# A change to a kernel

A Trainium2 kernel in raw Bass. Each change is traced through the code before it is run; then its result is given, and at the end why.

## The inputs

From the reference program:

~~~python
D_MODEL = 2048
BATCH = 1
SEQ = 512
DEPTH = 1
PLE_DIM = 256
D_CONV = D_MODEL // 2
CONV_K = 3
D_REC = D_MODEL // 2
HG_HEAD_DIM = 128
HG_HEADS = D_REC // HG_HEAD_DIM
HG_VDIM = D_REC // HG_HEADS
CHUNK = 64
EPS = 1e-6
LB_FLOOR = 1e-30
IN_SPLITS = [D_CONV, D_CONV, D_CONV, D_CONV,
             D_REC, D_REC, D_REC, D_REC,
             D_MODEL, D_MODEL]
IN_COLS = sum(IN_SPLITS)
ATTN_WIDTH = D_MODEL // 2
HEAD_DIM_ATTN = 128
N_HEADS_ATTN = ATTN_WIDTH // HEAD_DIM_ATTN
DILATION_PATTERNS = ((128, 1), (512, 4), (2048, 16))
RET_WIDTH = D_MODEL // 2
N_HEADS_RET = 4
RET_V_DIM = RET_WIDTH // N_HEADS_RET
RET_QK_DIM = RET_V_DIM // 2
RET_CHUNK = 128
MIX_WIDTH = ATTN_WIDTH + RET_WIDTH
IN_SPLIT_SIZES = (ATTN_WIDTH, ATTN_WIDTH, ATTN_WIDTH, ATTN_WIDTH,
                  N_HEADS_RET * RET_QK_DIM, N_HEADS_RET * RET_QK_DIM, RET_WIDTH, RET_WIDTH)
IN_PROJ_WIDTH = sum(IN_SPLIT_SIZES)
NORM_EPS = 1e-6
MASK_VALUE = -1e30
_drawn_inputs = setup_inputs
def setup_inputs(seed=0):
    out = dict(first_inputs(seed))
    for name, value in second_inputs(seed + 1).items():
        if name != "x":
            out[name + "_2"] = value
    return out
def setup_inputs(seed=0):
    import zlib
    import numpy as np
    out = dict(_drawn_inputs(seed))
    spreads = {}
    factors = {'norm_mix_g': 3.964,
     'hg_norm_g': 8.0,
     'ple_norm_g': 8.0,
     'final_norm_g': 2.703,
     'norm_gain_2': 8.0,
     'b_ada_2': 3.572,
     'final_gain_2': 2.844}
    for name, (base, spread) in spreads.items():
        noise = np.random.default_rng([zlib.crc32(name.encode()), seed]).standard_normal(out[name].shape)
        drawn = base * np.exp(spread * noise) if base else spread * noise
        out[name] = __import__('jax').numpy.asarray(drawn.astype(out[name].dtype))
    for name, factor in factors.items():
        out[name] = (out[name] * factor).astype(out[name].dtype)
    return out
~~~

## The kernel

This version passes the check below. Parts that the changes do not touch are left out, as marked.

~~~python
from collections import deque
import numpy as np
import concourse.bass as bass
from concourse import mybir
F32 = mybir.dt.float32
F32R = mybir.dt.float32r
F16 = mybir.dt.float16
U16 = mybir.dt.uint16
ALU = mybir.AluOpType
ACT = mybir.ActivationFunctionType
S = 512
D = 2048
# ... lines 13 to 17 left out
SIG = "sigmoid_and_others"
NRAW, NSPL = 4, 3
AHEAD = 2
NDENSE = 6
# ... lines 22 to 24 left out
for _n, _w in [("mix_g", 16), ("conv", 24), ("lb", 8), ("hg_g", 8), ("ple_g", 16), ("fin_g", 16),
               ("ng", 16), ("b_ada", 48), ("fg2", 16)]:
# ... lines 27 to 29 left out
class Signal:
    def __init__(self, nc, name, by=1):
        self.sem, self.by, self.n, self.at = nc.alloc_semaphore(name), by, 0, {}
    def step(self, *events):
        self.n += self.by
        for e in events:
            assert e not in self.at, e
            self.at[e] = self.n
        return self.by
class Engine:
    def __init__(self, e):
        self.e, self.met, self.table = e, {}, None
    def wait_ge(self, signal, value):
        if self.met.get(signal, 0) < value:
            self.e.wait_ge(signal.sem, value)
            self.met[signal] = value
    def use(self, table):
        if table != self.table:
            self.e.preload_act_table_set(table)
            self.table = table
# ... lines 50 to 79 left out
def idle(n):
    for _ in range(n):
        yield
class Turns:
    def __init__(self):
        self.chores, self.specials, self.pace, self.owed = deque(), deque(), 1.0, 0.0
# ... lines 86 to 104 left out
        self.part, self.n = part, 0
# ... lines 106 to 110 left out
def _plan():
    cg, bg, xa, za, q, fl, iv, og = [1024 * i for i in range(8)]
    ga, gb = 8192, 10240
    def add(name, w, row0, nk, col0):
        GROUPS.append((name, w, row0, nk, col0))
    for half in range(2):
        for name, c in (("fl", fl), ("q", q), ("iv", iv), ("cg", cg), ("xa", xa), ("bg", bg), ("za", za)):
            add((name, half), "w_in", 0, 16, c + 512 * half)
    for half in range(2):
# ... lines 120 to 127 left out
    for g in range(4):
        add(("gate", g), "w_gate", 0, 16, 512 * g)
# ... lines 130 to 137 left out
_plan()
NK = {name: nk for name, _, _, nk, _ in GROUPS}
FIRST = {}
UNITS = []
# ... lines 142 to 148 stand in the diff
KEPT = range(FIRST["out", 3], FIRST["out", 3] + NKEPT)
LASTU = range(FIRST["out", 3], len(UNITS))
KORDER = list(range(8, 16)) + list(range(8))
SEVEN = range(FIRST["ga", 0], FIRST["wa", 0])
PRODUCTS = ("11", "12", "s2", "s3", "s1", "s4", "22")
SLOT = {"11": 0, "12": 1, "22": 2, "s3": 3, "s1": 4, "s2": 5, "s4": 6}
FIRST_HALF, SECOND_HALF = slice(0, 256), slice(256, 512)
NADA = 7
YPLACE = [j // 2 + 4 * (j % 2) for j in range(8)]
ADA_ZONES = (28, 98)
SQUARES_AFTER = {112: (1, 4), 140: (4, 8), 168: (8, 12)}
def hi_upto(n, k):
    if n < 2:
        return k + 1
    return min(n + AHEAD if n or k else 0, len(UNITS) - 1) + 1
def lo_upto(n, k):
    return hi_upto(n, k) if n < 2 else min(hi_upto(n, k), n + AHEAD + k % 2)
def load_upto(n, k):
    return min(lo_upto(n, k) + NRAW, len(UNITS))
def feed_upto(k, nk, ahead):
    return min((k if k < 2 else k - k % 2 + 1) + 1 + ahead, nk)
def build(nc, xT, pT, vec, logits, cst, masks, ident, w_in, w_a, w_b, w_o, w_gate, w_proj,
          w_ada, crow, w_in2, w_out2, fg2row, out):
    weights = {"w_in": w_in, "w_a": w_a, "w_b": w_b, "w_o": w_o, "w_gate": w_gate, "w_proj": w_proj,
               "w_in2": w_in2, "w_out2": w_out2}
    T, A, V, G, Y = (Engine(e) for e in (nc.tensor, nc.scalar, nc.vector, nc.gpsimd, nc.sync))
    base = 16512
    def sb(name, shape, dt, at):
        return nc.alloc_sbuf_tensor_at(name, [128] + shape, dt, offset=base + at)
    RAW = sb("RAW", [NRAW, 2, 512], F32, 0)
    WH = sb("WH", [NSPL, 2, 512], F32R, 16384)
    WL = sb("WL", [NSPL, 2, 512], F32R, 28672)
    XH = sb("XH", [16, 512], F32R, 40960)
    XL = sb("XL", [16, 512], F32R, 73728)
    C0 = 106496
    ONES_R = sb("ONES_R", [128], F32R, C0)
    ONES = ONES_R[:, :].bitcast(F32)
    ONE0 = sb("ONE0", [128], F32, 73728 + 10 * 2048)
    IDN = sb("IDN", [128], F32, C0 + 512)
    MASK = sb("MASK", [8, 128], U16, C0 + 1024)
    VV = sb("V", [NVEC], F32, C0 + 3072)
    MOD = sb("MOD", [48], F32, C0 + 3072 + 4 * NVEC)
    SM = sb("SM", [96], F32, C0 + 3264 + 4 * NVEC)
    LOGI = sb("LOGI", [8], F32, C0 + 3648 + 4 * NVEC)
    W0 = C0 + 3680 + 4 * NVEC
# ... lines 194 to 200 left out
        return KEPT_L[:, m - KEPT[0]] if m in KEPT else WL[:, m % NSPL]
    WH7 = [sb(f"WH7_{u}", [7, 256], F32R, at) for u, at in enumerate((W0 + 80896, W0 + 24576, 16384))]
    WL7 = [sb(f"WL7_{u}", [7, 256], F32R, at) for u, at in enumerate((W0 + 92160, W0 + 73728, 23552))]
    SUMS = [sb(f"SUMS{u}", [4, 256], F32, at) for u, at in enumerate((W0 + 88064, 30720))]
    HF = [sb(f"HF{u}", [6, 256], F32, at) for u, at in enumerate((W0 + 81920, W0 + 24576))]
    T2 = sb("T2", [8, 256], F32, W0 + 73728)
    TXH = sb("TXH", [3, 8, 256], F32R, W0)
    TXL = sb("TXL", [3, 8, 256], F32R, W0 + 49152)
    OUT7 = [sb(f"OUT7_{u}", [4, 512], F32, W0 + 32768 + 8192 * u) for u in range(2)]
# ... lines 210 to 215 stand in the diff
        if m in SEVEN:
            n = m - SEVEN[0]
            if n < 2:
                return [(xlo, ("t2", 7))]
            return [(dense, ("unit", m - 3 if n > 2 else SEVEN[0] - 1))]
        if m - SEVEN[-1] in (1, 2, 3):
            return [(dense, ("unit", SEVEN[-2])), (lo, SEVEN[-1])]
        if m in KEPT:
            return [(xlo, ("y", KORDER[-1])), (side, ("ao", 7))]
        if m in LASTU:
            return [(dense, ("unit", KEPT[0] - 1))]
        return [(dense, ("unit", m - NSPL))] * (m >= NSPL)
# ... lines 228 to 234 left out
    bank = [nc.alloc_psum_tensor(f"bank{i}", [128, 512], F32) for i in range(8)]
    dense = Signal(nc, "dense_matmuls")
    side = Signal(nc, "side_matmuls")
    hi = Signal(nc, "weights_hi")
    lo = Signal(nc, "weights_lo")
    xhi = Signal(nc, "operand_hi")
    xlo = Signal(nc, "operand_lo")
    ev_a = Signal(nc, "bank_read_by_act")
    ev_d = Signal(nc, "bank_read_by_dve")
# ... lines 244 to 246 left out
    raw = [Signal(nc, f"raw{i}", 16) for i in range(NRAW)]
# ... lines 248 to 263 left out
    held = {b: None for b in range(8)}
    banks = {}
    shared = [False]
    def take(n, low, high):
        got = [b for b in age if shared[0] or low <= b < high][:n]
        for b in got:
            age.remove(b)
            age.append(b)
        return got
    def special_bank(key, by, event):
        b = take(1, NDENSE, 8)[0]
        banks[key] = b
        was, held[b] = held[b], (by, event)
        return bank[b], was
    def free_by(name):
        return ev_a if name[0] in ("iv", "cg", "proj", "gate", "kr", "vr", "qa", "ka", "va") else ev_d
    pe_turns, act_turns, dve_turns, sp_turns = Turns(), Turns(), Turns(), Turns()
    def pe_dense(name, xh, xl, ready, swap=False, kmap=None, fed=False, cols=slice(0, 512)):
        nk = NK[name]
        mine = take(4, 0, NDENSE)
        banks[name] = mine
        gone = [held[b] for b in mine]
        for i, b in enumerate(mine):
            held[b] = (free_by(name), (name, i))
        for k in range(nk):
# ... lines 289 to 296 left out
            for q, i, parts in work:
# ... lines 298 to 306 left out
                for j in parts:
# ... lines 308 to 318 left out
                    ins = nc.tensor.matmul(bank[b][:, cols], l, r[:, cols], start=first, stop=final)
                    done = [(name, i)] * (j == 2 and q == nk - 1)
# ... lines 321 to 326 left out
    made = {"hi": 0, "lo": 0, "load": 0}
    def act_dense(name, feed=None, ahead=2):
        for k in range(NK[name]):
            n = FIRST[name] + k // 2
            while made["hi"] < hi_upto(n, k):
                m = made["hi"]
                made["hi"] += 1
                if m == 0:
                    yield from feed.upto(1)
                    A.wait_ge(ld["w0"], (yield ld["w0"], 0))
                    nc.scalar.copy(WH[:, 0, 0], RAW[:, 0, 0]).then_inc(hi.sem, hi.step("first"))
                    A.wait_ge(raw[0], (yield raw[0], 0))
                    nc.scalar.copy(WH[:, 0, 1], RAW[:, 0, 1]).then_inc(hi.sem, hi.step(0))
                    continue
                A.wait_ge(raw[m % NRAW], (yield raw[m % NRAW], m))
                for signal, event in split_free(m):
                    A.wait_ge(signal, (yield signal, event))
# ... lines 344 to 350 stand in the diff
                    A.wait_ge(dve, (yield dve, ("gated_weights", m)))
                nc.scalar.copy(high_of(m), RAW[:, m % NRAW]).then_inc(hi.sem, hi.step(m))
            if feed:
                yield from feed.upto(feed_upto(k, NK[name], ahead))
# ... lines 355 to 360 stand in the diff
            while made["lo"] < lo_upto(n, k):
                m = made["lo"]
                made["lo"] += 1
                if m == 0:
                    yield from feed.upto(1)
                    for k2, event in ((0, "first"), (1, 0)):
                        V.wait_ge(hi, (yield hi, event))
                        nc.vector.tensor_tensor(WL[:, 0, k2], RAW[:, 0, k2], WH[:, 0, k2].bitcast(F32), ALU.subtract
                                                ).then_inc(lo.sem, lo.step(event))
                    continue
                if m in SEVEN:
# ... lines 372 to 379 stand in the diff
                    nc.vector.tensor_tensor(WL7[u][:, 0:3], raw_blocks(m)[:, 0:3], WH7[u][:, 0:3].bitcast(F32),
                                            ALU.subtract).then_inc(lo.sem, lo.step(("plain", m)))
                    V.wait_ge(hi, (yield hi, m))
                    nc.vector.tensor_tensor(WL7[u][:, 3:7], sums_of(m)[:, :, :], WH7[u][:, 3:7].bitcast(F32),
                                            ALU.subtract).then_inc(lo.sem, lo.step(m))
                    continue
# ... lines 386 to 388 left out
                nc.vector.tensor_tensor(low_of(m), RAW[:, m % NRAW], high_of(m).bitcast(F32),
                                        ALU.subtract).then_inc(lo.sem, lo.step(m))
                if m + 1 in LASTU:
                    V.wait_ge(raw[(m + 1) % NRAW], (yield raw[(m + 1) % NRAW], m + 1))
                    V.wait_ge(ld["gate"], (yield ld["gate"], 1))
                    nc.vector.tensor_tensor(RAW[:, (m + 1) % NRAW], RAW[:, (m + 1) % NRAW], GB[:, :], ALU.mult
                                            ).then_inc(dve.sem, dve.step(("gated_weights", m + 1)))
                if 0 <= m - FIRST["qr", 0] < 8:
                    yield from shift_dve(m)
            if feed:
                yield from feed.upto(feed_upto(k, NK[name], ahead))
# ... lines 400 to 405 stand in the diff
            row, col = RAW[:, m % NRAW, k2], MOD[:, k:k + 1]
            if k == 0:
                V.wait_ge(dve, (yield dve, "mod"))
                nc.vector.tensor_scalar(BQ[:, :], row, col, None, ALU.mult).then_inc(dve.sem, dve.step(("bq", 0)))
            else:
                V.wait_ge(dve, (yield dve, ("bq", k - 1)))
                nc.vector.scalar_tensor_tensor(out=BQ[:, :], in0=row, scalar=col, in1=BQ[:, :], op0=ALU.mult,
                                               op1=ALU.add).then_inc(dve.sem, dve.step(("bq", k)))
    def load_unit():
        m = made["load"]
        made["load"] += 1
        w, row, col = UNITS[m]
        if m >= NRAW:
            Y.wait_ge(lo, (yield lo, m - NRAW))
            if 0 <= m - NRAW - FIRST["qr", 0] < 8:
# ... lines 421 to 430 stand in the diff
                          ).then_inc(raw[m % NRAW].sem, raw[m % NRAW].step(m))
    def sp_dense(name):
        for k in range(NK[name]):
            n = FIRST[name] + k // 2
            while made["load"] < load_upto(n, k):
                yield from load_unit()
# ... lines 437 to 488 stand in the diff
                                ).then_inc(ev_d.sem, ev_d.step(at["s2"]))
        nc.vector.tensor_tensor(quarter(out, 0, 0), quarter(out, 0, 0), product["12"], ALU.add
                                ).then_inc(ev_d.sem, ev_d.step(at["12"]))
# ... lines 492 to 498 stand in the diff
        nc.vector.tensor_tensor(quarter(out, 1, 1), quarter(out, 1, 0), product["s1"], ALU.add
                                ).then_inc(ev_d.sem, ev_d.step(at["s1"]))
        V.wait_ge(dense, (yield dense, at["s4"]))
        nc.vector.tensor_tensor(quarter(out, 0, 1), product["s4"], quarter(out, 0, 1), ALU.subtract
                                ).then_inc(ev_d.sem, ev_d.step(at["s4"]))
# ... lines 504 to 529 stand in the diff
        V.wait_ge(dve, (yield dve, ("o", 7)))
        V.wait_ge(o_turned, (yield o_turned, 7))
        V.wait_ge(o_turned2, (yield o_turned2, 7))
        def split(k):
            if k == 0:
                V.wait_ge(ya_spilled, (yield ya_spilled, 0))
            V.wait_ge(xhi, (yield xhi, ("t", k)))
            nc.vector.tensor_tensor(TXL[:, :, k], HF[k % 2][:, 3:6], TXH[:, :, k].bitcast(F32), ALU.subtract
                                    ).then_inc(xlo.sem, xlo.step(("t", k)))
        def split_second(k):
            V.wait_ge(xhi, (yield xhi, ("t2", k)))
            nc.vector.tensor_tensor(XL[:, k, SECOND_HALF], T2[:, k], XH[:, k, SECOND_HALF].bitcast(F32),
                                    ALU.subtract).then_inc(xlo.sem, xlo.step(("t2", k)))
        for u in range(8):
            t = HF[u % 2]
            if u > 1:
                V.wait_ge(xlo, (yield xlo, ("t", u - 2)))
            nc.vector.tensor_tensor(t[:, 0:4].rearrange("p (a b) c -> p a (b c)", a=2),
                                    XH[:, u:u + 9:8].bitcast(F32), XL[:, u:u + 9:8].bitcast(F32), ALU.add
# ... lines 549 to 554 left out
            nc.vector.tensor_tensor(T2[:, u], t[:, 3], t[:, 4], ALU.subtract).then_inc(dve.sem, dve.step(("t2", u)))
# ... lines 556 to 569 left out
    def token_sums_act():
        yield from idle(7)
        A.wait_ge(dve, (yield dve, ("o", 7)))
        def split_second(k):
            A.wait_ge(dense, (yield dense, ("unit", FIRST["og", 1] + k // 2)))
            nc.scalar.copy(XH[:, k, SECOND_HALF], T2[:, k]).then_inc(xhi.sem, xhi.step(("t2", k)))
        for u in range(8):
# ... lines 577 to 580 left out
            nc.scalar.copy(TXH[:, :, u], HF[u % 2][:, 3:6]).then_inc(xhi.sem, xhi.step(("t", u)))
# ... lines 582 to 586 left out
            yield
        yield from split_second(7)
    def weight_sums_dve(m):
        blocks, sums = raw_blocks(m), sums_of(m)
# ... lines 591 to 608 stand in the diff
            ins.then_inc(side.sem, side.step(event))
    def ones_sum2(out, high, low, event):
        nc.tensor.matmul(out[:, :], ONES_R[:, :], high, start=True, stop=False)
        nc.tensor.matmul(out[:, :], ONES_R[:, :], low, start=False, stop=True
                         ).then_inc(side.sem, side.step(event))
    def rsqrt_act(key, m, y):
        A.use(LNEXP)
# ... lines 616 to 649 left out
    VN = sb("VN", [4, 512], F32, W0 + 24576)
    O = sb("O", [8, 512], F32, W0 + 32768)
    YA = sb("YA", [8, 512], F32, W0 + 49152)
# ... lines 653 to 658 left out
    AT = sb("AT", [512], F32, W0 + 86272)
    KT = sb("KT", [3, 128], F32, W0 + 88320)
    ST = sb("ST", [3, 128], F32, W0 + 89856)
# ... lines 662 to 665 left out
    ATD = AT[:, :].rearrange("p (c x) -> p c x", x=128)
    CH = [slice(128 * c, 128 * c + 128) for c in range(4)]
# ... lines 668 to 672 left out
                                 ).then_inc(xhi.sem, xhi.step(("raw", k)))
# ... lines 674 to 693 left out
                op0=ALU.mult, op1=ALU.subtract).then_inc(xlo.sem, xlo.step(("raw", k)))
# ... lines 695 to 877 left out
    QUERIES = XX[:, 1]
# ... lines 879 to 882 left out
    def hgrn_pe(i, hh):
        half = hh // 4
# ... lines 885 to 902 left out
        def within_tiles(lev, b, at):
            h = 1 << (lev - 1)
            T.wait_ge(dve, (yield dve, ("xl", hh, lev)))
            for n in range(16):
# ... lines 907 to 909 left out
                ins = nc.tensor.matmul(b[y:y + 32, c].rearrange("p (n x) -> p n x", x=h), t,
# ... lines 911 to 919 left out
        def across_halves(b):
            T.wait_ge(dve, (yield dve, ("xl", hh, 7)))
            x = level_rows(7)
            for n in range(8):
                c, p = n // 2, n % 2
                ins = tile_product(b, 64 * (c % 2) + 32 * p, 64 + 64 * (c // 2),
                                   x[:, 64 * n - 32 * p:64 * n - 32 * p + 32], x[:, 128 * c + 64:128 * c + 128])
            return ins
        def chunk_sums(b):
# ... lines 929 to 932 left out
            for c in range(3):
                ins = nc.tensor.matmul(b[:, CH[c]], KT[:, c], VN[:, c, 128 * i:128 * i + 128], start=True, stop=True)
            ins.then_inc(side.sem, side.step(("sums", hh)))
# ... lines 936 to 940 left out
        ins = yield from within_tiles(3, b, 256)
# ... lines 942 to 949 left out
        ins = yield from across_halves(b)
# ... lines 951 to 963 left out
        for c in range(4):
            ins = nc.tensor.matmul(b[:, CH[c]], AT[:, CH[c]], VN[:, c, 128 * i:128 * i + 128],
                                   start=True, stop=c == 0)
            if c:
                ins = nc.tensor.matmul(b[:, CH[c]], QUERIES[:, CH[c]], ST[:, c - 1], start=False, stop=True)
# ... lines 969 to 973 left out
        half = hh // 4
# ... lines 975 to 1023 left out
    def hgrn_dve(i, hh):
        half = hh // 4
        lf, kk, q, r = LF[:, i], KK[:, i], Q[:, i], RR[:, :]
        def take_diagonal():
# ... lines 1028 to 1034 left out
            for y in range(0, 128, 32):
# ... lines 1036 to 1038 left out
                ins = nc.vector.copy_predicated(ATD[rows, :, rows], msk, src)
            ins.then_inc(dve.sem, dve.step(("take", hh, 0)))
        def take_pairs():
# ... lines 1042 to 1044 left out
            for y in range(0, 128, 32):
# ... lines 1046 to 1048 left out
                ins = nc.vector.copy_predicated(ATD[rows, :, y + 1:y + 32:2], msk, src)
            ins.then_inc(dve.sem, dve.step(("take", hh, 1)))
        def take_within(lev):
            h = 1 << (lev - 1)
            at = 256 if lev in (3, 5) else 0
# ... lines 1054 to 1058 left out
                                      ).then_inc(dve.sem, dve.step(("take", hh, lev)))
        def take_across(lev):
# ... lines 1061 to 1064 left out
            for odd in range(2):
                for p in range(2):
                    if lev == 6:
                        y, rows, cols, at = 64 * p + 32 * odd, slice(64 * p, 64 * p + 32), 64 * p + 32, 0
                    else:
                        y, rows, cols, at = 64 * odd + 32 * p, slice(32 * p, 32 * p + 32), 64, 64
                    src = b[y:y + 32, at:at + 2 * w].rearrange("p (c t) -> p c t", c=2)
                    dst = ATD[rows, odd::2, cols:cols + w]
                    ins = nc.vector.tensor_copy(dst, src)
            ins.then_inc(dve.sem, dve.step(("take", hh, lev)))
# ... lines 1075 to 1193 left out
    YH = sb("YH", [8, 512], F32R, W0)
    YL = sb("YL", [8, 512], F32R, W0 + 16384)
# ... lines 1196 to 1204 left out
    gates_dram = nc.dram_tensor("gates_dram", [128, 32, 512], F32, kind="Internal").ap()
# ... lines 1206 to 1252 left out
    def split_act(tag, dst, src, made_by, gone=None, place=None):
        for k in place or range(len(made_by)):
            A.wait_ge(made_by[k][0], (yield made_by[k]))
            if gone:
                A.wait_ge(gone[k][0], (yield gone[k]))
            nc.scalar.copy(dst[:, k], src[:, k]).then_inc(xhi.sem, xhi.step((tag, k)))
            yield
    def split_dve(tag, dst, src, high, n, gone=None, place=None):
        for k in place or range(n):
            V.wait_ge(xhi, (yield xhi, (tag, k)))
            if gone:
                V.wait_ge(gone[k][0], (yield gone[k]))
            nc.vector.tensor_tensor(dst[:, k], src[:, k], high[:, k].bitcast(F32), ALU.subtract
# ... lines 1266 to 1272 stand in the diff
    M_MADE = [(dve, ("m", j)) for j in range(16)]
    def load_c(q):
        nc.gpsimd.dma_start(c_row(q), crow[:, 512 * q:512 * q + 512].partition_broadcast(128)
# ... lines 1276 to 1283 left out
    def load_ada(n):
        if n >= NADA:
            G.wait_ge(dve, (yield dve, ("ada", n - NADA)))
        if n >= ADA_ZONES[0]:
            G.wait_ge(xlo, (yield xlo, ("o", 7)))
        if n >= ADA_ZONES[1]:
            G.wait_ge(dense, (yield dense, (("wa", 3), 3)))
        nc.gpsimd.dma_start(ada_row(n), w_ada[n]).then_inc(ada_loaded(n).sem, ada_loaded(n).step(n))
    def squares_pool(first, last):
# ... lines 1293 to 1364 left out
    BQ = sb("BQ", [512], F32, W0 + 98688)
# ... lines 1366 to 1448 left out
    def rows_of(feed, n):
        for i in range(1, n + 1):
            yield from feed.upto(i)
            yield
# ... lines 1453 to 1472 left out
    YY = sb("Y", [16, 512], F32, W0 + 32768)
# ... lines 1474 to 1482 left out
    KR = [sb("KR0", [4, 512], F32R, W0 + 16384), sb("KR1", [4, 512], F32R, W0)]
    VAR = [sb("VR0", [4, 512], F32R, W0 + 24576), sb("VR1", [4, 512], F32R, W0 + 8192)]
    TR = sb("TR", [4, 512], F32R, W0 + 81408)
# ... lines 1486 to 1537 left out
    def three(b, high, low, right_high, right_low, start=True, stop=True):
        nc.tensor.matmul(b, high, right_high, start=start, stop=False)
        nc.tensor.matmul(b, high, right_low, start=False, stop=False)
        return nc.tensor.matmul(b, low, right_high, start=False, stop=stop)
# ... lines 1542 to 1545 left out
    def retention_pe(r, left):
# ... lines 1547 to 1557 left out
        for u in range(2):
# ... lines 1559 to 1562 left out
            for c in range(4):
                T.wait_ge(act, (yield act, ("rph", r, c)))
                T.wait_ge(dve, (yield dve, ("rpl", r, c)))
                ins = three(b[:, :], TR[:, 2 + u, 128 * c:128 * c + 128],
# ... lines 1567 to 1674 left out
        half, j = h // 4, h % 4
# ... lines 1676 to 1691 left out
    def values_pe(h):
        half, j = h // 4, h % 4
# ... lines 1694 to 1699 left out
        for c in range(4):
            ins = three(b[:, :], KR[half][:, j, 128 * c:128 * c + 128],
# ... lines 1702 to 1763 left out
    def attention_dve(h, left):
# ... lines 1765 to 1779 left out
        def sums(i):
# ... lines 1781 to 1896 left out
        turns = pe_turns
# ... lines 1898 to 1903 left out
        for half in range(2):
# ... lines 1905 to 1942 left out
        for half in range(2):
# ... lines 1944 to 1948 left out
        for half in range(2):
# ... lines 1950 to 1974 left out
    def second_norm_pe():
# ... lines 1976 to 1992 left out
        for i in range(4):
            t = slice(128 * i, 128 * i + 128)
            ins = nc.tensor.matmul(b[:, t], BQ[:, t], ONES, start=True, stop=True)
        ins.then_inc(side.sem, side.step("bias"))
        yield
    def late_dense_pe():
        b, was = special_bank("late", dve, ("o1", 3))
        T.wait_ge(was[0], (yield was))
        for q in range(16):
# ... lines 2002 to 2005 left out
            ins = nc.tensor.matmul(b[:, :], XH[:, kk, LATE], wl, start=False, stop=q == 15)
# ... lines 2007 to 2019 left out
    def late_norm_pe():
# ... lines 2021 to 2025 left out
        for g in range(3):
# ... lines 2027 to 2030 left out
            for n in range(4):
                ins = nc.tensor.transpose(b[:, CH[n]], X3[:, 4 * g + n, LATE], IDN[:, :])
            ins.then_inc(side.sem, side.step(("turned", g)))
    def act_program():
        turns = act_turns
# ... lines 2036 to 2040 left out
        for half in range(2):
# ... lines 2042 to 2059 left out
            for i in range(4):
                A.wait_ge(dense, (yield dense, (("iv", half), i)))
                nc.scalar.copy(VN[:, i], bank[banks["iv", half][i]][:, :]
                               ).then_inc(ev_a.sem, ev_a.step((("iv", half), i)))
# ... lines 2064 to 2066 left out
            for i in range(4):
                A.wait_ge(dense, (yield dense, (("cg", half), i)))
                A.wait_ge(dve, (yield dve, ("lf", half, 3)))
                nc.scalar.copy(CGB[:, i, 2:], bank[banks["cg", half][i]][:, :]
                               ).then_inc(ev_a.sem, ev_a.step((("cg", half), i)))
# ... lines 2072 to 2075 left out
        turns.chores.append(token_sums_act())
        yield from act_dense(("og", 0))
        yield from silu_act(("og", 0), SILU_BEFORE)
        yield from act_dense(("og", 1))
        yield from turns.finish(turns.specials)
        yield from silu_act(("og", 1), SILU_BEFORE)
        ya_feed = Feed(split_act("ya", YH, YA, YA_MADE, place=YPLACE))
# ... lines 2083 to 2093 stand in the diff
            if g == 1:
                turns.chores.append(rows_of(Feed(split_act("o", XH, O, O_MADE, GATES_GONE)), 8))
            yield from act_dense(("wa", g), None if g else ya_feed, 4)
        m_feed = Feed(split_act("m", XH, M, M_MADE, O_GONE))
        for g in range(4):
            if g == 3:
                turns.chores.append(rows_of(m_feed, 16))
# ... lines 2101 to 2103 left out
        for g in range(4):
            turns.pace = 1.8 if g else 1.2
            yield from act_dense(("wo", g), None if g else m_feed)
            if g == 0:
                A.wait_ge(ld["p"], (yield ld["p"], 0))
                A.wait_ge(dve, (yield dve, ("ada", ADA_ZONES[1] - 1)))
                A.wait_ge(xlo, (yield xlo, ("o", 7)))
# ... lines 2111 to 2127 left out
        turns.pace = 1.0
# ... lines 2129 to 2152 left out
                                     ).then_inc(ev_a.sem, ev_a.step((("gate", g), i)))
# ... lines 2154 to 2186 left out
        for half in range(2):
# ... lines 2188 to 2197 left out
        for half in range(2):
# ... lines 2199 to 2292 left out
                             ).then_inc(act.sem, act.step("s3"))
# ... lines 2294 to 2420 left out
    def dve_program():
        turns = dve_turns
# ... lines 2423 to 2429 left out
        for half in range(2):
# ... lines 2431 to 2454 left out
            turns.chores.append(conv_dve(half))
            yield from dve_dense(("bg", half))
            yield from turns.finish(turns.chores)
# ... lines 2458 to 2466 left out
        turns.chores.append(token_sums_dve())
# ... lines 2468 to 2470 left out
        yield from turns.finish(turns.specials)
        yield from silu_dve(("og", 1), [O[:, 4 + i] for i in range(4)])
        ya_feed = Feed(split_dve("ya", YL, YA, YH, 8, YL_GONE, YPLACE))
# ... lines 2474 to 2483 stand in the diff
            if g == 1:
                turns.chores.append(rows_of(Feed(split_dve("o", XL, O, XH, 8)), 8))
            yield from dve_dense(("wa", g), None if g else ya_feed, 4)
# ... lines 2487 to 2491 left out
        m_feed = Feed(split_dve("m", XL, M, XH, 16))
        for g in range(4):
            if g == 3:
                turns.chores.append(rows_of(m_feed, 16))
# ... lines 2496 to 2527 left out
        turns.pace = 1.0
# ... lines 2529 to 2572 left out
        for half in range(2):
# ... lines 2574 to 2578 left out
        for half in range(2):
# ... lines 2580 to 2606 left out
        for g in range(4):
            yield from dve_dense(("out", g), y_feed["dve"])
            for i in range(4):
# ... lines 2610 to 2612 left out
                if g < 3:
                    ins = nc.vector.scalar_tensor_tensor(
                        out=X3[:, j], in0=bank[banks["out", g][i]][:, :], scalar=MOD[:, 32 + j:33 + j],
                        in1=X3[:, j], op0=ALU.mult, op1=ALU.add)
                else:
                    ins = nc.vector.tensor_tensor(X3[:, j, EARLY], X3[:, j, EARLY], bank[banks["out", g][i]][:, EARLY],
                                                  ALU.add)
                ins.then_inc(ev_d.sem, ev_d.step((("out", g), i)))
        yield from turns.finish(turns.specials)
        yield from to_end(last_norms_dve())
    def pool_program():
        G.wait_ge(dense, (yield dense, (("fl", 0), 3)))
        nc.gpsimd.memset(AT[:, :], 0.0).then_inc(pool.sem, pool.step("at0"))
        nc.gpsimd.memset(CGB[:, :, 0:2], 0.0).then_inc(pool.sem, pool.step("pad"))
        for hh in range(8):
            if hh:
                G.wait_ge(act, (yield act, ("low", hh - 1, 8)))
                nc.gpsimd.memset(RR[:, :], 0.0).then_inc(pool.sem, pool.step(("r", hh)))
                yield from turn_keys(G, nc.gpsimd, hh - 1, keys_turned2, BLOCKS[8:])
                yield from turn_head(G, nc.gpsimd, hh - 1, o_turned2, BLOCKS[8:])
            else:
# ... lines 2634 to 2639 stand in the diff
                G.wait_ge(act, (yield act, ("sq2u", u, j)))
                if j > 1:
                    G.wait_ge(pool, (yield pool, ("acc2u", u, j - 1)))
# ... lines 2643 to 2645 left out
        G.wait_ge(spilled, (yield spilled, 15))
        G.wait_ge(xlo, (yield xlo, ("h2", 15)))
# ... lines 2648 to 2651 left out
        for j in range(1, 12):
            G.wait_ge(act, (yield act, ("sq3", j)))
            if j == 1:
                nc.gpsimd.memset(EPS1, EPS).then_inc(pool.sem, pool.step("eps"))
            else:
                G.wait_ge(pool, (yield pool, ("acc3", j - 1)))
# ... lines 2658 to 2664 left out
    def sp():
        turns = sp_turns
# ... lines 2667 to 2669 left out
        def load_half(k, signal):
            w, row, col = UNITS[0]
# ... lines 2672 to 2682 left out
        for half in range(2):
# ... lines 2684 to 2691 left out
        def spill_ya():
            yield from idle(4)
            Y.wait_ge(dve, (yield dve, ("silu", ("za", 1), 3)))
            nc.sync.dma_start(ya_dram, YA[:, :, :]).then_inc(ya_spilled.sem, ya_spilled.step(0))
            yield
        def spill_heads():
            yield from idle(2)
            Y.wait_ge(dve, (yield dve, ("silu", ("og", 1), 3)))
            nc.sync.dma_start(o_dram, O[:, :, :]).then_inc(o_spilled.sem, o_spilled.step(0))
            yield
        turns.chores.append(spill_ya())
        yield from sp_dense(("og", 0))
# ... lines 2704 to 2713 stand in the diff
        def reload_rest():
            yield
# ... lines 2716 to 2722 stand in the diff
            Y.wait_ge(xlo, (yield xlo, ("ya", YPLACE[7])))
            for g in range(1, 4):
                load_gate(ld[f"sga{g}"], 0, M[:, 4 * g:4 * g + 4], g)
                yield from idle(4)
        def next_gate(g):
            yield
            if g:
                Y.wait_ge(ev_d, (yield ev_d, (("wb", g - 1), 3)))
            else:
                Y.wait_ge(dve, (yield dve, ("ada", ADA_ZONES[0] - 1)))
            load_gate(ld["sgb"], g, SG[:, :, :], 4 + g)
            yield
        turns.chores.append(spill_heads())
        for name in ("ga", "gb"):
            for g in range(4):
                if name == "gb" and g == 3:
                    turns.chores.append(reload_ya())
                    turns.chores.append(reload_rest())
                yield from sp_dense((name, g))
        turns.pace = 1.4
# ... lines 2743 to 2762 left out
        turns.pace = 1.2
        yield from sp_dense(("wo", 0))
        yield from turns.finish(turns.chores)
        turns.pace = 1.8
# ... lines 2767 to 2769 left out
        turns.pace = 1.0
# ... lines 2771 to 2795 left out
                              ).then_inc(ld["gate"].sem, ld["gate"].step(j))
# ... lines 2797 to 2844 left out
~~~

## The check

Each version is built for the chip and then run in the instruction-level simulator with its race detector on. The run must end, and the outputs must be finite and agree with the reference within bounds. A version can fail by a data race, a semaphore race, a deadlock, NaN or inf, wrong values, a read of memory that it has not written, or a refusal by the build. The simulator fills memory that was never written with NaN and refuses most reads of bytes that still belong to an earlier tile.

## Change 1, to the kernel above

~~~diff
--- before.py
+++ after.py
@@ -142,7 +142,10 @@
 for _name, _w, _r, _nk, _c in GROUPS:
     FIRST[_name] = len(UNITS)
     for _k in range(0, _nk, 2):
-        _row = _r + (_k + 8) % 16 * 128 if _name[0] == "out" else _r + _k * (64 if _name[0] in ("ga", "gb") else 128)
+        if _name[0] in ("ga", "gb"):
+            UNITS.append((_w, _k % 8 * 128, _c + 256 * (_k // 8)))
+            continue
+        _row = _r + (_k + 8) % 16 * 128 if _name[0] == "out" else _r + _k * 128
         UNITS.append((_w, _row, _c))
 EARLY, LATE = slice(0, 384), slice(384, 512)
 NKEPT = 5
@@ -210,6 +213,8 @@
     def sums_of(m):
         n = m - SEVEN[0]
         return SUMS[0 if n < 2 else (n + 1) % 2]
+    XHL = sb("XHL", [2, 16, 512], F32R, 40960)
+    TXHL = sb("TXHL", [2, 12288], F32R, W0)
     def raw_blocks(m):
         return RAW[:, m % NRAW].rearrange("p a (b c) -> p (a b) c", c=256)
     def split_free(m):
@@ -344,7 +349,8 @@
                 if m in SEVEN:
                     u = (m - SEVEN[0]) % 3
                     nc.scalar.copy(WH7[u][:, 0:3], raw_blocks(m)[:, 0:3]).then_inc(hi.sem, hi.step(("plain", m)))
-                    A.wait_ge(dve, (yield dve, ("s4", m)))
+                    by = dve if m - SEVEN[0] < 3 else pool
+                    A.wait_ge(by, (yield by, ("s4", m)))
                     nc.scalar.copy(WH7[u][:, 3:7], sums_of(m)[:, :, :]).then_inc(hi.sem, hi.step(m))
                     continue
                 if m in LASTU:
@@ -355,6 +361,10 @@
             if name[0] == "z" and k == 15:
                 act_turns.rest(2)
             yield from act_turns.after_step()
+            if name[0] in ("ga", "gb") and k % 8 == 7:
+                part = (name, k // 8)
+                yield from seven_out_act(part)
+                act_turns.specials.append(seven_gate_act(part))
     def dve_dense(name, feed=None, ahead=2):
         for k in range(NK[name]):
             n = FIRST[name] + k // 2
@@ -372,8 +382,6 @@
                     u = (m - SEVEN[0]) % 3
                     if m - SEVEN[0] < 3:
                         yield from weight_sums_dve(m)
-                    if m - SEVEN[0] > 1 and m + 1 in SEVEN:
-                        yield from weight_sums_dve(m + 1)
                     V.wait_ge(hi, (yield hi, ("plain", m)))
                     for signal, event in split_free(m):
                         V.wait_ge(signal, (yield signal, event))
@@ -400,6 +408,10 @@
             if name[0] == "z" and k == 15:
                 dve_turns.rest(2)
             yield from dve_turns.after_step()
+            if name[0] in ("ga", "gb") and k % 8 == 7:
+                part = (name, k // 8)
+                yield from seven_out_dve(part)
+                dve_turns.specials.append(seven_fold_dve(part))
     def shift_dve(m):
         for k2 in range(2):
             k = 2 * (m - FIRST["qr", 0]) + k2
@@ -421,10 +433,10 @@
                 Y.wait_ge(dve, (yield dve, ("bq", 2 * (m - NRAW - FIRST["qr", 0]) + 1)))
         if m in SEVEN:
             s = raw[m % NRAW]
-            nc.sync.dma_start(raw_blocks(m)[:, 0:4:3], weights[w][row:row + 128, col:col + 512]
-                              .rearrange("p (b c) -> p b c", c=256)).then_inc(s.sem, s.step())
-            nc.sync.dma_start(raw_blocks(m)[:, 1:3], weights[w][row + 1024:row + 1152, col:col + 512]
-                              .rearrange("p (b c) -> p b c", c=256)).then_inc(s.sem, s.step(m))
+            for block, r, c in ((0, row, col), (3, row, col + 128), (1, row + 1024, col), (2, row + 1024, col + 128)):
+                nc.sync.dma_start(raw_blocks(m)[:, block].rearrange("p (q c) -> p q c", q=2),
+                                  weights[w][r:r + 256, c:c + 128].rearrange("(q p) c -> p q c", p=128)
+                                  ).then_inc(s.sem, s.step(*([m] if block == 2 else [])))
             return
         nc.sync.dma_start(RAW[:, m % NRAW], weights[w][row:row + 256, col:col + 512]
                           .rearrange("(k p) n -> p k n", p=128)
@@ -437,52 +449,53 @@
             if name[0] == "z" and k == 15:
                 sp_turns.rest(2)
             yield from sp_turns.after_step()
-    def token_block(which, u):
-        return {"11": (XH[:, u, FIRST_HALF], XL[:, u, FIRST_HALF]),
-                "12": (XH[:, u + 8, FIRST_HALF], XL[:, u + 8, FIRST_HALF]),
-                "s4": (XH[:, u + 8, SECOND_HALF], XL[:, u + 8, SECOND_HALF]),
-                "s2": (XH[:, u, SECOND_HALF], XL[:, u, SECOND_HALF]),
-                "22": (TXH[:, 0, u], TXL[:, 0, u]),
-                "s1": (TXH[:, 1, u], TXL[:, 1, u]),
-                "s3": (TXH[:, 2, u], TXL[:, 2, u])}[which]
+    def token_pair(which, u):
+        row, half = {"11": (u, FIRST_HALF), "12": (u + 8, FIRST_HALF), "s4": (u + 8, SECOND_HALF),
+                     "s2": (u, SECOND_HALF), "22": (u, None), "s1": (8 + u, None), "s3": (16 + u, None)}[which]
+        return XHL[:, :, row, half] if half else TXHL[:, :, 256 * row:256 * row + 256]
     def seven_pe(name):
-        mine = take(7, 0, 8)
-        banks[name] = mine
-        gone = [held[b] for b in mine]
-        for i, b in enumerate(mine):
-            held[b] = (ev_d if i else ev_a, (name, i))
         for u in range(8):
-            n = FIRST[name] + u
+            if u % 4 == 0:
+                part = (name, u // 4)
+                mine = take(7, 0, 8)
+                banks[part] = mine
+                gone = [held[b] for b in mine]
+                for i, b in enumerate(mine):
+                    held[b] = (ev_d if i else ev_a, (part, i))
+            n, v = FIRST[name] + u, u % 4
             w = (n - SEVEN[0]) % 3
-            T.wait_ge(xhi, (yield xhi, ("t2", u)))
-            T.wait_ge(xlo, (yield xlo, ("t2", u)))
+            T.wait_ge(xhi, (yield xhi, ("t2", 2 * v + 1)))
+            T.wait_ge(xlo, (yield xlo, ("t2", 2 * v + 1)))
             for i, which in enumerate(PRODUCTS):
-                right_high, right_low = token_block(which, u)
                 made_by = ("plain", n) if SLOT[which] < 3 else n
                 T.wait_ge(hi, (yield hi, made_by))
                 T.wait_ge(lo, (yield lo, made_by))
-                if u == 0 and gone[i]:
+                if v == 0 and gone[i]:
                     T.wait_ge(gone[i][0], (yield gone[i]))
-                for j in range(2):
-                    b = bank[mine[i]][:, 256 * j:256 * j + 256]
-                    left_high = WH7[w][:, SLOT[which], 128 * j:128 * j + 128]
-                    left_low = WL7[w][:, SLOT[which], 128 * j:128 * j + 128]
-                    nc.tensor.matmul(b, left_high, right_high, start=u == 0 and j == 0, stop=False, skip_group_check=True)
-                    nc.tensor.matmul(b, left_high, right_low, start=False, stop=False, skip_group_check=True)
-                    ins = nc.tensor.matmul(b, left_low, right_high, start=False, stop=u == 7, skip_group_check=True)
-                done = [(name, i)] * (u == 7) + [("unit", n)] * (i == 6)
+                whole = bank[mine[i]][:, :].rearrange("p (a t) -> p a t", a=2)
+                for q in range(2):
+                    pair = token_pair(which, 2 * v + q)
+                    left_high = WH7[w][:, SLOT[which], 128 * q:128 * q + 128]
+                    left_low = WL7[w][:, SLOT[which], 128 * q:128 * q + 128]
+                    nc.tensor.matmul(whole, left_high, pair, start=v == 0 and q == 0, stop=False, skip_group_check=True)
+                    ins = nc.tensor.matmul(bank[mine[i]][:, 256:512], left_low, pair[:, 0], start=False,
+                                           stop=v == 3 and q == 1, skip_group_check=True)
+                done = [(part, i)] * (v == 3) + [("unit", n)] * (i == 6)
                 if done:
                     ins.then_inc(dense.sem, dense.step(*done))
                 if i in (3, 6):
                     yield from pe_turns.after_step()
-    def gate_index(name):
-        return name[1] + 4 * (name[0] == "gb")
+    def gate_index(part):
+        (name, g), h = part
+        return 2 * (g + 4 * (name == "gb")) + h
+    def out_of(part):
+        return OUT7[gate_index(part) % 2]
     def quarter(out, half, tokens):
-        return out[:, 2 * half:2 * half + 2, 256 * tokens:256 * tokens + 256]
-    def seven_out_dve(name):
-        out = OUT7[gate_index(name) % 2]
-        product = {which: bank[banks[name][i]][:, :].rearrange("p (j t) -> p j t", j=2) for i, which in enumerate(PRODUCTS)}
-        at = {which: (name, i) for i, which in enumerate(PRODUCTS)}
+        return out[:, 2 * half + tokens]
+    def seven_out_dve(part):
+        out = out_of(part)
+        product = {which: bank[banks[part][i]][:, :] for i, which in enumerate(PRODUCTS)}
+        at = {which: (part, i) for i, which in enumerate(PRODUCTS)}
         V.wait_ge(ev_a, (yield ev_a, at["11"]))
         V.wait_ge(dense, (yield dense, at["s2"]))
         nc.vector.tensor_tensor(quarter(out, 1, 0), product["s2"], quarter(out, 0, 0), ALU.subtract
@@ -492,7 +505,7 @@
         V.wait_ge(dense, (yield dense, at["s1"]))
         V.wait_ge(ev_d, (yield ev_d, at["s2"]))
         nc.vector.tensor_tensor(quarter(out, 0, 1), quarter(out, 1, 0), product["s1"], ALU.add
-                                ).then_inc(ev_d.sem, ev_d.step((name, "u4")))
+                                ).then_inc(ev_d.sem, ev_d.step((part, "u4")))
         nc.vector.tensor_tensor(quarter(out, 1, 0), quarter(out, 1, 0), product["s3"], ALU.subtract
                                 ).then_inc(ev_d.sem, ev_d.step(at["s3"]))
         V.wait_ge(ev_d, (yield ev_d, at["s3"]))
@@ -504,26 +517,30 @@
         V.wait_ge(dense, (yield dense, at["22"]))
         nc.vector.tensor_tensor(quarter(out, 1, 0), quarter(out, 1, 0), product["22"], ALU.subtract
                                 ).then_inc(ev_d.sem, ev_d.step(at["22"]))
-    def seven_out_act(name):
-        out, n = OUT7[gate_index(name) % 2], gate_index(name)
-        A.wait_ge(dense, (yield dense, (name, 0)))
+    def seven_fold_dve(part):
+        out = out_of(part)
+        V.wait_ge(ev_d, (yield ev_d, (part, PRODUCTS.index("22"))))
+        nc.vector.tensor_tensor(out[:, :, FIRST_HALF], out[:, :, FIRST_HALF], out[:, :, SECOND_HALF], ALU.add
+                                ).then_inc(dve.sem, dve.step(("fold", part)))
+        yield
+    def seven_out_act(part):
+        out, n = out_of(part), gate_index(part)
+        A.wait_ge(dense, (yield dense, (part, 0)))
         if n < 2:
             A.wait_ge(o_spilled, (yield o_spilled, 0))
         else:
             A.wait_ge(gates_spilled[n % 2], (yield gates_spilled[n % 2], n - 2))
-        nc.scalar.copy(quarter(out, 0, 0), bank[banks[name][0]][:, :].rearrange("p (j t) -> p j t", j=2)
-                       ).then_inc(ev_a.sem, ev_a.step((name, 0)))
-    def seven_gate_act(name):
-        out, n = OUT7[gate_index(name) % 2], gate_index(name)
-        yield
-        for half, last in enumerate(("s4", "22")):
-            A.wait_ge(ev_d, (yield ev_d, (name, PRODUCTS.index(last))))
-            A.use(SIG)
-            nc.scalar.activation(out[:, 2 * half:2 * half + 2], out[:, 2 * half:2 * half + 2], ACT.Sigmoid
-                                 ).then_inc(act.sem, act.step(("gate", n, half)))
-            yield
-        A.wait_ge(act, (yield act, ("gate", n, 1)))
-        nc.scalar.dma_start(gates_dram[:, 4 * n:4 * n + 4], out[:, :, :]
+        nc.scalar.copy(quarter(out, 0, 0), bank[banks[part][0]][:, :]).then_inc(ev_a.sem, ev_a.step((part, 0)))
+    def seven_gate_act(part):
+        out, n = out_of(part), gate_index(part)
+        yield
+        A.wait_ge(dve, (yield dve, ("fold", part)))
+        A.use(SIG)
+        nc.scalar.activation(out[:, :, FIRST_HALF], out[:, :, FIRST_HALF], ACT.Sigmoid
+                             ).then_inc(act.sem, act.step(("gate", n)))
+        yield
+        A.wait_ge(act, (yield act, ("gate", n)))
+        nc.scalar.dma_start(gates_dram[:, 2 * n:2 * n + 2].rearrange("p a (b t) -> p (a b) t", b=2), out[:, :, FIRST_HALF]
                             ).then_inc(gates_spilled[n % 2].sem, gates_spilled[n % 2].step(n))
     def token_sums_dve():
         yield from idle(7)
@@ -591,18 +608,26 @@
         V.wait_ge(raw[m % NRAW], (yield raw[m % NRAW], m))
         if m - SEVEN[0] == 2:
             V.wait_ge(dense, (yield dense, ("unit", SEVEN[0] - 1)))
-        elif m - SEVEN[0] in (0, 1):
+        else:
             V.wait_ge(xlo, (yield xlo, ("t", 7)))
             if m != SEVEN[0]:
                 V.wait_ge(lo, (yield lo, m - 1))
-        else:
-            V.wait_ge(lo, (yield lo, m - 2))
         nc.vector.tensor_tensor(sums[:, 0:2], blocks[:, 0:3:2], blocks[:, 3:4].broadcast_to([128, 2, 256]), ALU.add
                                 ).then_inc(dve.sem, dve.step(("s13", m)))
         V.wait_ge(dve, (yield dve, ("s13", m)))
         nc.vector.tensor_tensor(sums[:, 2], sums[:, 1], blocks[:, 0], ALU.add).then_inc(dve.sem, dve.step(("s2", m)))
         V.wait_ge(dve, (yield dve, ("s2", m)))
         nc.vector.tensor_tensor(sums[:, 3], blocks[:, 1], sums[:, 2], ALU.add).then_inc(dve.sem, dve.step(("s4", m)))
+    def weight_sums_pool(m):
+        blocks, sums = raw_blocks(m), sums_of(m)
+        G.wait_ge(raw[m % NRAW], (yield raw[m % NRAW], m))
+        G.wait_ge(lo, (yield lo, m - 2))
+        nc.gpsimd.tensor_tensor(sums[:, 0:2], blocks[:, 0:3:2], blocks[:, 3:4].broadcast_to([128, 2, 256]), ALU.add
+                                ).then_inc(pool.sem, pool.step(("s13", m)))
+        G.wait_ge(pool, (yield pool, ("s13", m)))
+        nc.gpsimd.tensor_tensor(sums[:, 2], sums[:, 1], blocks[:, 0], ALU.add).then_inc(pool.sem, pool.step(("s2", m)))
+        G.wait_ge(pool, (yield pool, ("s2", m)))
+        nc.gpsimd.tensor_tensor(sums[:, 3], blocks[:, 1], sums[:, 2], ALU.add).then_inc(pool.sem, pool.step(("s4", m)))
     def ones_sum(out, src, event=None, start=True, stop=True):
         ins = nc.tensor.matmul(out[:, :], ONES, src, start=start, stop=stop)
         if event:
@@ -1266,7 +1291,7 @@
                                     ).then_inc(xlo.sem, xlo.step((tag, k)))
             yield
     YA_MADE = [(ld[f"ya{j % 4}"], 0) for j in range(8)]
-    YL_GONE = [(dense, ("unit", FIRST["gb", 3] + 2 * (j % 4) + 1 if j < 4 else SEVEN[-3])) for j in range(8)]
+    YL_GONE = [(dense, ("unit", FIRST["gb", 3] + 4 + j if j < 4 else SEVEN[-3])) for j in range(8)]
     O_MADE = [(ld["o"], 0)] * 8
     GATES_GONE = [(dense, ("unit", SEVEN[-1]))] * 8
     O_GONE = [(dense, ("unit", FIRST["wb", 3] + j // 2)) for j in range(8)] + GATES_GONE
@@ -2083,11 +2108,9 @@
         for name in ("ga", "gb"):
             for g in range(4):
                 if name == "gb" and g == 3:
-                    turns.chores.append(idle(9))
-                    turns.chores.append(rows_of(ya_feed, 4))
+                    turns.chores.append(idle(13))
+                    turns.chores.append(rows_of(ya_feed, 2))
                 yield from act_dense((name, g))
-                yield from seven_out_act((name, g))
-                turns.specials.append(seven_gate_act((name, g)))
         turns.specials.append(ada_act())
         turns.pace = 1.4
         for g in range(4):
@@ -2474,10 +2497,9 @@
         for name in ("ga", "gb"):
             for g in range(4):
                 if name == "gb" and g == 3:
-                    turns.chores.append(idle(9))
-                    turns.chores.append(rows_of(ya_feed, 4))
+                    turns.chores.append(idle(13))
+                    turns.chores.append(rows_of(ya_feed, 2))
                 yield from dve_dense((name, g))
-                yield from seven_out_dve((name, g))
         turns.specials.append(ada_dve())
         turns.pace = 1.4
         for g in range(4):
@@ -2634,6 +2656,8 @@
                 nc.gpsimd.memset(RR[:, :], 0.0).then_inc(pool.sem, pool.step(("r", hh)))
         yield from turn_keys(G, nc.gpsimd, 7, keys_turned2, BLOCKS[8:])
         yield from turn_head(G, nc.gpsimd, 7, o_turned2, BLOCKS[8:])
+        for m in SEVEN[3:]:
+            yield from weight_sums_pool(m)
         yield from ada_pool()
         for j in range(1, 12):
             for u in range(2):
@@ -2704,10 +2728,11 @@
         yield from sp_dense(("og", 1))
         yield from turns.finish(turns.specials)
         def reload_ya():
+            yield from idle(9)
             for k in range(4):
-                yield from idle(3)
-                Y.wait_ge(dense, (yield dense, ("unit", FIRST["gb", 3] + 2 * k + 1)))
+                Y.wait_ge(dense, (yield dense, ("unit", FIRST["gb", 3] + 4 + k)))
                 nc.sync.dma_start(YA[:, k:k + 5:4], ya_dram[:, 2 * k:2 * k + 2]).then_inc(ld[f"ya{k}"].sem, ld[f"ya{k}"].step(0))
+                yield
                 yield
         def load_gate(signal, event, dst, n):
             nc.sync.dma_start(dst, gates_dram[:, 4 * n:4 * n + 4]).then_inc(signal.sem, signal.step(event))
@@ -2716,7 +2741,7 @@
             Y.wait_ge(xlo, (yield xlo, ("ya", YPLACE[6])))
             load_gate(ld["sga0"], 0, M[:, 0:4], 0)
             yield
-            for n in (6, 7):
+            for n in (14, 15):
                 Y.wait_ge(gates_spilled[n % 2], (yield gates_spilled[n % 2], n))
             nc.sync.dma_start(O[:, :, :], o_dram).then_inc(ld["o"].sem, ld["o"].step(0))
             yield from idle(4)
~~~

### Trace

1. The hunks, in order.
- `UNITS`: ga/gb units become row `_k % 8 * 128`, column `_c + 256 * (_k // 8)`.
- New tensors: `XHL` [2,16,512] at 40960, `TXHL` [2,12288] at W0.
- `act_dense`: `("s4", m)` comes from `pool` for n ≥ 3; `seven_out_act` and `seven_gate_act` run per part at k = 7, 15.
- `dve_dense`: the look-ahead `weight_sums_dve(m + 1)` goes; `seven_out_dve` and `seven_fold_dve` run per part.
- `load_unit`: four DMAs per unit on `raw[m % 4]`.
- `token_pair`, `seven_pe`: seven banks every four units, 512-wide operands read from `XHL` and `TXHL`.
- `seven_out_*`, fold, gate: `OUT7` rows of 512, `gates_dram` rows 2n, 2n+1.
- `weight_sums_pool`: sums on GpSimd for `SEVEN[3:]`.
- `YL_GONE`, the idles, `reload_ya` and the spill indices (14, 15) are retimed.

2. Do weights and tokens still pair? `_k` = 0, 2, 4, 6 gives rows 0, 256, 512, 768 at column `_c`; `_k` = 8..14 repeats them at `_c + 256`. Each block is [128, 2, 128] with `"(q p) c"`, so slice q of unit v holds rows 256v + 128q, or 1024 more for blocks 1 and 2. For the products read from `XHL`, `token_pair(which, 2 * v + q)` picks token row 2v+q or 2v+q+8. For v = 3, q = 1 that is weight row 896 with token row 7, and 1920 with 15. The contraction matches.

3. Can a partial count meet the wait on `raw`? Only the last DMA records `m`, at 64 above the slot's previous total. The next load into the slot stands behind `Y.wait_ge(lo, (yield lo, m - NRAW))`. The value needs all four completions.

4. Is the accumulation sound? The matmul with `start=v == 0 and q == 0` writes `whole`, all 512 columns of the bank. The Trainium skill, "PSUM — Partial Sum Buffer", states that a first matmul clears the bank's written bits and sets them on the columns it writes, so every later matmul adds. Columns 0:256 collect high·high; 256:512 collect high·low plus low·high. The fold adds the halves after the linear combination. Reuse at u = 4 stands behind `gone[i]`, the `(part, i)` events on `ev_a` and `ev_d`.

5. Does the spill land correctly? n = 2G + h, so DRAM row 2n + half is 4G + 2h + half, column 512G + 256h + 128·half. `"(a b)"` equals `2 * half + tokens`. For n = 15 the rows are 30 and 31 of 32. The fold waits `ev_d` at "22", the last evacuation; the sigmoid waits `("fold", part)`; the DMA waits `("gate", n)`. The next writer of the same `OUT7` waits `gates_spilled[n % 2]` for n − 2, and the DVE writes follow `ev_a` "11". `O` occupies W0+32768..49152, both `OUT7` buffers, and its reload waits 14 and 15, the last of each parity.

6. Are the GpSimd sums ordered and legal? All operands are fp32 SBUF. n = 3 writes `SUMS[0]`, last used by n = 1; n = 4 writes `SUMS[1]`, last used by n = 2; n = 63 writes `SUMS[0]` after n = 61. `G.wait_ge(lo, (yield lo, m - 2))` covers the DVE read, and that `lo` step itself waited `hi` at m − 2, covering the ACT read. The three Pool instructions wait on each other through `pool`. DVE reads the sums after `hi` m, which follows pool `("s4", m)`. The reload of the RAW slot waits `lo` m, later still. The removed look-ahead call took only its own waits with it.

7. Is there a cycle? At k = 7 ACT has issued `hi` up to unit 5, which needs dense unit 2 and pool sums 5, which need `lo` 3, issued by k = 3. `seven_out_act` then waits `(part, 0)` in unit 3, whose weights are ready. DVE at k = 7 has `lo_upto` = 6 and evacuates; unit 4 can then start. In gb 3, `reload_ya` waits unit 4 from about k = 9, long after that load was issued. The pacing in `Turns` and the body of `ada_pool` are left out. The printed waits all point backwards.

8. Do the retimed overwrites clear their readers? `YA` row k is `TXL[0, 2k:2k+2]` and row k+4 is `TXL[1, 2k:2k+2]`; the last reader is v = k of part 1, unit `FIRST["gb", 3] + 4 + k`, which is the wait. `YH` rows lie over `TXH[0]`, `TXH[1]` likewise and follow `ld["ya…"]`. `YL` rows 0..3 lie over `TXH[2]` and wait unit 4 + j. Rows 4..7 lie over `WH7[1]` at W0+24576; `SEVEN[-3]` is n = 61, and 61 % 3 = 1. Each overwrite has its wait.

9. Are the new names addressed correctly? `XHL[:, 1]` starts at 40960 + 32768 = 73728, the start of `XL`. `TXHL[:, 1]` starts at W0 + 49152, the start of `TXL`; row 23 ends at element 6144, the end of [3,8,256]. The steps 8192 and 12288 are below the 16-bit limit. No new bytes are taken: `TXHL` ends at W0+98304, below `BQ` at W0+98688.

10. Who writes those bytes under the names `XHL` and `TXHL`? Both are separate allocations from `alloc_sbuf_tensor_at`, not views, unlike `ONES = ONES_R[:, :].bitcast(F32)`. They occur only in their declarations and in `token_pair`. The writers are `nc.scalar.copy(XH[:, k, SECOND_HALF], T2[:, k])`, the subtraction into `XL[:, k, SECOND_HALF]`, `nc.scalar.copy(TXH[:, :, u], ...)` and the subtraction into `TXL[:, :, k]`, all under the old names. The first matmul of ga 0, product "11", reads `XHL[:, :, 0, FIRST_HALF]`: bytes 40960.. last written as `XH` and 73728.. last written as `XL`. The waits on `xhi` and `xlo` at `("t2", 1)` order the data in time but do not pass the bytes to the new tensor. The simulator refuses most reads of bytes that still belong to another tile, and no instruction ever writes `XHL`. `TXHL` has the same defect at product "s3".

11. Weighing. Layout, accumulation, pool sums, overwrites and wait cycles each closed on a printed line. The read in step 10 stays open and occurs on every schedule, at the first matmul of `seven_pe` for ga 0, before any fold or reload runs. The addresses are right, so the values would agree if the read were let through; that is the remaining chance of a pass. The forecast is a refused read of `XHL`, whose bytes belong to `XH` and `XL`.

Verdict before the run: it reads memory that it has not written, or goes out of bounds (chance of passing: 36 in 100).

### Result

The version read memory that it had not written, or went out of bounds.

~~~text
RuntimeError: Attempt to read data for sbuf tensor XHL_81 (id: 38) accessed memory that's potentially conflicting with
  - XH_52 (line 180, 
~~~

## Trying a fix

Step 10 names this fault. The refused tensor XHL_81 is its `XHL`; XH_52, given with line 180, is its `XH`, the owner of the bytes. The message is cut after "line 180, ", so further owners are unseen. `TXHL` over `TXH` and `TXL` repeats the slip.

~~~diff
--- before.py
+++ after.py
@@ -182,6 +182,6 @@
     WH = sb("WH", [NSPL, 2, 512], F32R, 16384)
     WL = sb("WL", [NSPL, 2, 512], F32R, 28672)
-    XH = sb("XH", [16, 512], F32R, 40960)
-    XL = sb("XL", [16, 512], F32R, 73728)
+    XHL = sb("XHL", [2, 16, 512], F32R, 40960)
+    XH, XL = XHL[:, 0], XHL[:, 1]
     C0 = 106496
     ONES_R = sb("ONES_R", [128], F32R, C0)
@@ -208,12 +208,10 @@
     HF = [sb(f"HF{u}", [6, 256], F32, at) for u, at in enumerate((W0 + 81920, W0 + 24576))]
     T2 = sb("T2", [8, 256], F32, W0 + 73728)
-    TXH = sb("TXH", [3, 8, 256], F32R, W0)
-    TXL = sb("TXL", [3, 8, 256], F32R, W0 + 49152)
+    TXHL = sb("TXHL", [2, 48, 256], F32R, W0)
+    TXH, TXL = (TXHL[:, i, 0:24].rearrange("p (a b) c -> p a b c", b=8) for i in range(2))
     OUT7 = [sb(f"OUT7_{u}", [4, 512], F32, W0 + 32768 + 8192 * u) for u in range(2)]
     def sums_of(m):
         n = m - SEVEN[0]
         return SUMS[0 if n < 2 else (n + 1) % 2]
-    XHL = sb("XHL", [2, 16, 512], F32R, 40960)
-    TXHL = sb("TXHL", [2, 12288], F32R, W0)
     def raw_blocks(m):
         return RAW[:, m % NRAW].rearrange("p a (b c) -> p (a b) c", c=256)
@@ -453,5 +451,5 @@
         row, half = {"11": (u, FIRST_HALF), "12": (u + 8, FIRST_HALF), "s4": (u + 8, SECOND_HALF),
                      "s2": (u, SECOND_HALF), "22": (u, None), "s1": (8 + u, None), "s3": (16 + u, None)}[which]
-        return XHL[:, :, row, half] if half else TXHL[:, :, 256 * row:256 * row + 256]
+        return XHL[:, :, row, half] if half else TXHL[:, :, row]
     def seven_pe(name):
         for u in range(8):
~~~

`XH`, `XL`, `TXH` and `TXL` become views, so the writers and the paired reads share one tensor; addresses and waits stay. The space total is unchanged: two planes of 49152 bytes from W0. Risks are a left-out line that needs a tensor rather than a view, an ownership check that counts the gap inside `TXHL` between the two pieces, and a fault in the new schedule that the refused read hid. A pass is somewhat likelier than not. Chance of passing: 66 in 100.

The patched version passed the check.

The pass confirms that one tensor per pair, with the old names as views, cures the fault for the check; the patched version was not run on a chip. The patch gives up no part of the change and adds no wait. The `TXHL` half was not tested alone: the failing run stopped at `XHL`. The risk about the gap inside `TXHL` did not come true. The printed lines show no third place to mend.

## Why change 1 failed

The rule comes from the message and the check: for most reads, bytes must be read through the tensor that last wrote them, even where another tensor has the same address. Before the change `token_block` met it by reading each high and low block under the name that its writer used, `XH`, `XL`, `TXH` or `TXL`. Addresses and waits are the same in change 1 and in the patched version, so the patch only quiets the check; by the code the refusal is the checker's objection only (chip not run).

On a chip. Only the checker objects to this; by the code and the pages no harm to the result on a chip follows (not run).

The trace in hindsight. The forecast was right, and step 10 decided it.

The `XH` and `XL` writers quoted in step 10 cover `SECOND_HALF`; the first read is of `FIRST_HALF`, whose writers stand in left-out lines. In step 7, "about k = 9" was a guess, because it rests on the left-out pacing of `Turns`.

The result settles the doubt of step 11: the read is not let through. The patched version keeps the layout, accumulation, GpSimd sums and retimed waits unchanged and passes, so the check found no fault in them. It refuses no read of `TXHL` there either.

To carry over. When a change declares a new tensor at a fixed offset over existing ones in order to read them together, check that every byte it reads was last written through that tensor or a view of it. A separate allocation that is read without such a write fails the simulator's ownership check in most reads, even with correct addresses and waits; slices of one allocation belong to the same tensor.
